# A change to a kernel

A Trainium2 kernel in raw Bass. Each change is traced through the code before it is run; then its result is given, and at the end why.

## The inputs

From the reference program:

~~~python
D_MODEL = 1024
BATCH = 1
SEQ = 1024
DEPTH = 1
DEC_BATCH = 1
DEC_SEQ = 256
PAST_LEN = 128
GRID_W = 64
D_MIX = D_MODEL
NA_HEADS = 8
NA_HEAD_DIM = D_MIX // 2 // NA_HEADS
NA_KH = 8
NA_KW = 16
DIFF_HEADS = 4
DIFF_HALF_DIM = D_MIX // 2 // DIFF_HEADS // 2
DIFF_V_DIM = 2 * DIFF_HALF_DIM
W_NA = NA_HEADS * NA_HEAD_DIM
W_DIFF = DIFF_HEADS * DIFF_V_DIM
D_IN = 3 * W_NA + 3 * W_DIFF
Q_BLOCK = 128
T5_BUCKETS = 32
T5_MAX_DIST = 128
N_EXPERTS = 16
CAPACITY_FACTOR = 2
D_EXPERT = 2816
EPS = 1e-6
kernel_name = 'hymba_na_diff_ec_encoder'
_drawn_inputs = setup_inputs
def setup_inputs(seed: int = 0) -> dict:
    key = jax.random.key(seed)
    ks = jax.random.split(key, 20)
    f32 = jnp.float32
    nrm = lambda k, shape, s: (jax.random.normal(k, shape, f32) * s)
    return {
        'x_prompt': nrm(ks[0], (BATCH, SEQ, D_MODEL), 1.0),
        'x_sample': nrm(ks[1], (DEC_BATCH, DEC_SEQ, D_MODEL), 1.0),
        'mix_norm_w': 1.0 + nrm(ks[2], (DEPTH, D_MODEL), 0.02),
        'w_in': nrm(ks[3], (DEPTH, D_MODEL, D_IN), D_MODEL ** -0.5),
        'na_rpb': nrm(ks[4], (DEPTH, NA_HEADS, 2 * NA_KH - 1, 2 * NA_KW - 1), 0.2),
        'na_norm_w': 1.0 + nrm(ks[5], (DEPTH, NA_HEAD_DIM), 0.02),
        't5_table': nrm(ks[6], (T5_BUCKETS, DIFF_HEADS), 0.2),
        'lambda_q1': nrm(ks[7], (DEPTH, DIFF_HALF_DIM), 0.1),
        'lambda_k1': nrm(ks[8], (DEPTH, DIFF_HALF_DIM), 0.1),
        'lambda_q2': nrm(ks[9], (DEPTH, DIFF_HALF_DIM), 0.1),
        'lambda_k2': nrm(ks[10], (DEPTH, DIFF_HALF_DIM), 0.1),
        'subln_w': 1.0 + nrm(ks[11], (DEPTH, DIFF_V_DIM), 0.02),
        'w_out': nrm(ks[12], (DEPTH, D_MIX, D_MODEL), D_MIX ** -0.5),
        'ffn_norm_w': 1.0 + nrm(ks[13], (DEPTH, D_MODEL), 0.02),
        'w_router': nrm(ks[14], (DEPTH, D_MODEL, N_EXPERTS), D_MODEL ** -0.5),
        'w_gate': nrm(ks[15], (DEPTH, N_EXPERTS, D_MODEL, D_EXPERT), D_MODEL ** -0.5),
        'w_up': nrm(ks[16], (DEPTH, N_EXPERTS, D_MODEL, D_EXPERT), D_MODEL ** -0.5),
        'w_down': nrm(ks[17], (DEPTH, N_EXPERTS, D_EXPERT, D_MODEL), D_EXPERT ** -0.5),
        'final_norm_w': 1.0 + nrm(ks[18], (D_MODEL,), 0.02),
    }
def setup_inputs(seed=0):
    import zlib
    import numpy as np
    out = dict(_drawn_inputs(seed))
    spreads = {}
    factors = {'na_norm_w': 3.61,
     'lambda_k1': 189.248,
     'lambda_q2': 6.619,
     'lambda_k2': 8.0,
     'subln_w': 5.106,
     'ffn_norm_w': 4.322,
     'final_norm_w': 24.401,
     'lambda_q1': 64.0}
    for name, (base, spread) in spreads.items():
        noise = np.random.default_rng([zlib.crc32(name.encode()), seed]).standard_normal(out[name].shape)
        drawn = base * np.exp(spread * noise) if base else spread * noise
        out[name] = __import__('jax').numpy.asarray(drawn.astype(out[name].dtype))
    for name, factor in factors.items():
        out[name] = (out[name] * factor).astype(out[name].dtype)
    return out
~~~

## The kernel

This version passes the check below. Parts that the changes do not touch are left out, as marked.

~~~python
import math
import numpy as np
import concourse.bass as bass
from concourse import mybir
from concourse.alu_op_type import AluOpType as ALU
F32 = mybir.dt.float32
F32R = mybir.dt.float32r
BF16 = mybir.dt.bfloat16
U32 = mybir.dt.uint32
ACT = mybir.ActivationFunctionType
AX_X = mybir.AxisListType.X
P = 128
D = 1024
KT = D // P
NPR, NSA = 1024, 256
T = NPR + NSA
TT = T // P
TPR = NPR // P
GW = 64
NA_H, NA_D, NA_KH, NA_KW = 8, 64, 8, 16
NDR, NDC = 2 * NA_KH - 1, 2 * NA_KW - 1
DF_H, DF_V = 4, 128
JOBS = 4
NE, FF = 16, 2816
FT = FF // P
CP, CS = 2 * NPR // NE, 2 * NSA // NE
CT = CP + CS
# ... lines 28 to 32 left out
UNITS = 2 * TT
PROJ = 4
STEP = UNITS + PROJ
# ... lines 36 to 61 left out
NA_TURN, NA_OUT, NA_F = na_fills()
DF_F = df_fills(TT)
U_V0 = 0
U_QK0 = U_V0 + 2 * TT
U_NA = U_QK0 + PROJ
U_V1 = U_NA + JOBS * STEP
U_DF = U_V1 + 2 * TT
U_WO = U_DF + (JOBS - 1) * STEP + UNITS
F_X = 0
F_NA = F_X + 2 * TT
F_DF = F_NA + JOBS * NA_F
# ... lines 73 to 80 left out
W_QKN, W_VB, W_QKD = 3, 7, 9
W_SLOT = [0, 1, 0, 0, 0, 0, 0, 1, 0, 1, 1, 1, 0, 1, 0, 1]
W_LOADS = [W_SLOT[:w + 1].count(W_SLOT[w]) for w in range(len(W_SLOT))]
GU = FT
# ... lines 85 to 88 left out
PARTS = 5
# ... lines 90 to 97 left out
class Own:
    def __init__(self, eng, sem):
        self.eng, self.sem, self.n, self.base = eng, sem, 0, 0
# ... lines 101 to 107 left out
    def end(self, turns):
        assert self.n - self.start == self.per, (self.n - self.start, self.per)
        self.n, self.base = self.start + turns * self.per, 0
def build(nc, x_prompt, x_sample, mix_norm_w, w_in, na_rpb, na_norm_w, t5_table, lambda_q1,
# ... lines 112 to 120 left out
    y_d = nc.dram_tensor("mixed", (T, D), F32).ap()
# ... lines 122 to 129 left out
    K = 1024
    BASE = (nc.sbuf_base + 63) // 64 * 64
    top = [0]
    def at(name, shape, dt, off):
        size = int(np.prod(shape[1:])) * (2 if dt == BF16 else 4)
        top[0] = max(top[0], off + size)
        return nc.alloc_sbuf_tensor_at(name, list(shape), dt, offset=BASE + off)
# ... lines 137 to 140 left out
    hT_h = at("hT_h", [P, KT, T], F32R, 0)
    hT_l = at("hT_l", [P, KT, T], F32R, 40 * K)
    qk_h = at("qk_h", [P, 2, T], F32R, 80 * K)
    qk_l = at("qk_l", [P, 2, T], F32R, 90 * K)
# ... lines 145 to 150 stand in the diff
    BT = at("BT", [P, 1920], F32, 152 * K)
    E = at("E", [P, 4, 1024], F32, 165 * K)
    PTs = at("PTs", [P, 2, 8, P], F32, 181 * K)
    o_all = at("o_all", [P, TT, P], F32, 189 * K)
    y_all = at("y_all", [P, TT, P], F32, 194 * K)
    Vj = at("Vj", [P, TT, P], F32, 199 * K)
    xin = [E[:, 0, :], E[:, 1, :], at("xin2", [P, D], F32, 189 * K)[:, :], at("xin3", [P, D], F32, 193 * K)[:, :]]
# ... lines 158 to 166 left out
    identf = after("identf", [P, P], F32)
# ... lines 168 to 172 left out
    lsum = after("lsum", [P, JOBS, TT, 2], F32)
    sso = after("sso", [P, TT, 2], F32)
    ca = after("ca", [P, 2 * TT], F32)
    cb = after("cb", [P, 2 * TT], F32)
    rl1 = after("rl1", [P, TT], F32)
    cf = after("cf", [P, TT], F32)
    half = after("half", [P, 4 * TT], F32)
    lam_s = after("lam_s", [P, 8], F32)
    naw = after("naw", [P, NA_D], F32)
    slw = after("slw", [P, DF_V], F32)
# ... lines 183 to 192 left out
    h2T = at("h2T", [P, KT, P], F32, 120 * K)
# ... lines 194 to 198 left out
    wrt = at("wrt", [P, KT, NE], F32, 76 * K)
    lg = at("lg", [P, 2, NE], F32, 76 * K + 512)
    eg = at("eg", [P, 2, NE], F32, 76 * K + 640)
    zer = at("zer", [P, NE], F32, 76 * K + 768)
    m8 = at("m8", [48, 8], F32, 76 * K + 832)
# ... lines 204 to 209 stand in the diff
    aff = after("aff", [P, TT, NE], F32)
    posm = after("posm", [P, TT, NE + 2], F32)
# ... lines 212 to 223 left out
    hx = at("hx", [P, FT, 2 * CT], F32R, 50 * K)
# ... lines 225 to 238 left out
    hh = at("hh", [P, 2, CT], F32, 124 * K + 256)
# ... lines 240 to 243 left out
    S = nc.alloc_psum_tensor("S", [P, 2, 1024], F32)
    PT = nc.alloc_psum_tensor("PT", [P, 2, 512], F32)
    O = nc.alloc_psum_tensor("O", [P, 512], F32)
    G = nc.alloc_psum_tensor("G", [P, 512], F32)
# ... lines 248 to 250 left out
    def sem(name):
        return nc.alloc_semaphore(name)
# ... lines 253 to 263 left out
    squared, rstd_ready, normed = sem("squared"), sem("rstd_ready"), sem("normed")
    turned, turned_hi, turned_copied = sem("turned"), sem("turned_hi"), sem("turned_copied")
    w_in_st = [sem("w_in_st0"), sem("w_in_st1")]
    w_rounded, w_split = sem("w_rounded"), sem("w_split")
    scores_ready, scores_read = sem("scores_ready"), sem("scores_read")
    proj_hi = sem("proj_hi")
    table_in, table_ready, te_clear = sem("table_in"), sem("table_ready"), sem("te_clear")
    vj_ready = sem("vj_ready")
# ... lines 272 to 282 stand in the diff
    wrt_in = sem("wrt_in")
    onehot_ready, idx_ps, idx_ready, idx_held = sem("onehot_ready"), sem("idx_ps"), sem("idx_ready"), sem("idx_held")
# ... lines 285 to 289 left out
    hidden_made, hidden_hi, hidden_ready, hidden_b = (sem("hidden_made"), sem("hidden_hi"),
                                                      sem("hidden_ready"), sem("hidden_b"))
# ... lines 292 to 314 left out
    def job(i):
        return slice(i, i + 1) if isinstance(i, int) else bass.ds(i, 1)
    with nc.Block() as block:
        @block.sync
        def _(sp):
# ... lines 320 to 331 left out
            def w_piece(w):
                w_slot_free(w)
                dst = w_st[:, W_SLOT[w], :].rearrange("p (k f) -> p k f", k=KT)
# ... lines 335 to 380 left out
            sp.wait_ge(scores_ready, U_DF + (JOBS - 1) * STEP)
            sp.dma_start(fwb[:, :], row_of_all(ffn_norm_w[0], D)).then_inc(wrt_in, 16)
            with nc.allow_non_contiguous_dma(reason="rows of 16 of the router"):
# ... lines 384 to 391 stand in the diff
                sp.dma_start(yt[:, t % 2, :], y_d[t * P:(t + 1) * P, :]).then_inc(y_in[t % 2], 16)
                sp.dma_start(xt[:, t % 2, :], x_rows(t)).then_inc(y_in[t % 2], 16)
            sp.wait_ge(w_split, NW + 4)
            with sp.Fori(0, NE) as e:
# ... lines 396 to 402 left out
            sp.dma_start(fnb[:, :], row_of_all(final_norm_w, D)).then_inc(fnb_in, 16)
# ... lines 404 to 414 left out
        def _(pe):
            pe.sem_inc(out_ready, 2)
            pe.sem_inc(pieces_done, NCV)
            def turn(f, blocks, src):
                reg, num = f
                for n in range(0, len(blocks), 4):
                    bank = (num + n // 4) % 2
                    if reg is not None:
# ... lines 423 to 425 left out
                    for m, b in enumerate(blocks[n:n + 4]):
                        mm = pe.transpose(PT[:, bank, m * P:(m + 1) * P], src(b), identf[:, :])
                    mm.then_inc(turned, 1)
            def three(out, lhs_h, lhs_l, rhs_h, rhs_l, first, last):
# ... lines 430 to 447 stand in the diff
                for c, ln in ([(0, 512), (512, 512)] if r % 2 == 0 else [(0, NSA)]):
                    for k in range(KT):
                        mm = three(S[:, r % 2, c:c + ln],
                                   w_h[:, k, i * P:(i + 1) * P], w_l[:, k, i * P:(i + 1) * P],
                                   hT_h[:, k, t0 + c:t0 + c + ln], hT_l[:, k, t0 + c:t0 + c + ln],
                                   k == 0, k == KT - 1)
                mm.then_inc(scores_ready, 1)
            def scores(n, u, t, hf, k0, chunks):
# ... lines 456 to 458 left out
                for at_, key, ln in chunks:
                    kk = slice(k0 + key, k0 + key + ln)
                    mm = three(S[:, u % 2, at_:at_ + ln], qk_h[rows, 0, q], qk_l[rows, 0, q],
                               qk_h[rows, 1, kk], qk_l[rows, 1, kk], True, True)
                mm.then_inc(scores_ready, 1)
            def values(o, par, fills_done, blocks, lhs, rhs, cols):
                pe.wait_ge(turned_copied, fills_done)
                pe.wait_ge(out_copied, o + (1 - O_DF))
                for m, b in enumerate(blocks):
                    mm = pe.matmul((O, G)[par][:, 0:cols], lhs(b), rhs(b),
                                   start=(m == 0), stop=(m == len(blocks) - 1))
                mm.then_inc(out_ready, 1)
            def na_values(i, t, hf, fills_done, keys, kt0):
                pe.wait_ge(turned_copied, fills_done)
                pe.wait_ge(oT_copied, i * TT + (t + 1))
                for b, n in enumerate(keys):
                    mm = pe.matmul((O, G)[t % 2][64 * hf:64 * hf + 64, 0:P],
                                   Vj[0:n, kt0 + b, 64 * hf:64 * hf + 64], PTs[0:n, hf, b, :],
                                   start=(b == 0), stop=(b == len(keys) - 1))
                mm.then_inc(out_ready, 1)
            pe.wait_ge(ident_ready, 1)
            def x_tile_turn(t):
                pe.wait_ge(normed, t + 1)
                turn((None, F_X + 2 * t), list(range(KT)), lambda b: xin[t % 4][:, b * P:(b + 1) * P])
            x_tile_turn(0)
            pe.wait_ge(w_split, 1)
            for t in range(TT):
# ... lines 486 to 492 stand in the diff
                project(U_QK0, r)
            with pe.Fori(0, JOBS) as i:
# ... lines 495 to 561 left out
            def wo_half(t, c):
                if c == 0:
                    pe.wait_ge(scores_read, U_WO + t - 1)
                    pe.wait_ge(turned_copied, wo_fill["y", t] + 2)
                cols = slice(c * 512, (c + 1) * 512)
                for k in range(KT):
                    mm = three(S[:, t % 2, cols], yT_h[:, t % 2, k, :], yT_l[:, t % 2, k, :],
                               wo_h[:, k, cols], wo_l[:, k, cols], k == 0, k == KT - 1)
                if c == 1:
                    mm.then_inc(scores_ready, 1)
            def router(t):
                pe.wait_ge(turned_copied, wo_fill["h", t] + 2)
# ... lines 574 to 606 stand in the diff
            mm.then_inc(selT_ps, 1)
            pe.wait_ge(selT_ready, 1)
# ... lines 609 to 612 left out
            def index_list(n):
# ... lines 614 to 617 left out
                for t in range(2):
                    mm = pe.matmul(O[0:CS, 8:8 + PARTS], ohs[:, t, :],
                                   NG[:, TPR + t, job(n - 1), 0:PARTS].rearrange("p a b -> p (a b)"),
                                   start=(t == 0), stop=(t == 1))
                mm.then_inc(idx_ps, 1)
            def x_turn(q):
                for m in range(2):
                    d = 2 * q + m
                    pe.transpose(PT[:, q % 2, m * CT:m * CT + CP], xe[:, d * P:(d + 1) * P], identf[:, :])
                    mm = pe.transpose(PT[:, q % 2, m * CT + CP:(m + 1) * CT], xes[:, d * P:(d + 1) * P],
# ... lines 628 to 641 left out
            with pe.Fori(0, NE) as e:
                pe.wait_ge(x_split, e * 4 + 4)
                pe.wait_ge(x_b, e * 4 + 4)
                for k in range(GU):
# ... lines 646 to 654 left out
                    for m in range(2):
                        f = slice(m * P, (m + 1) * P)
                        for kt in range(KT):
                            mm = low((Pg, Pu)[k % 2][m], wlk[:, kt, f], Xb[:, kt, :], kt == KT - 1)
# ... lines 659 to 666 left out
                for d in range(KT):
# ... lines 668 to 676 left out
                    for f0, f1 in ((0, FT - 2), (FT - 2, FT)) if d == 0 else ((0, FT),):
# ... lines 678 to 682 left out
                        for f in range(f0, f1):
                            mm = low(Pd[d % 2], wlk[:, f, :], hb[:, f, :], f == FT - 1)
# ... lines 685 to 688 left out
                    for q in ([(d - 3) // 2] if d in (3, 5) else [2, 3] if d == 7 else []):
                        pe.wait_ge(ysum_ready, e * KT + (2 + 2 * q + 2))
# ... lines 691 to 694 left out
                        for m in range(2):
                            src = yTe[:, (2 * q + m) % 4, :]
                            pe.transpose(PT[:, q % 2, m * P:(m + 1) * P], src[:, 0:CP], identf[:, :])
                            mm = pe.transpose(PT[0:CS, q % 2, 256 + m * P:256 + (m + 1) * P], src[:, CP:CT],
                                              identf[:, :])
                        mm.then_inc(yturned, 1)
        @block.scalar
        def _(act):
            act.sem_inc(out_copied, 2)
            act.sem_inc(oT_copied, 2)
            act.sem_inc(y_copied, 4)
            def w_round(w, i=None, slot=None):
# ... lines 707 to 713 stand in the diff
                               ACT.Copy).then_inc(w_rounded, 1)
            def h_round(t):
                for c in range(2):
                    f = F_X + 2 * t + c
                    act.wait_ge(turned, f + 1)
# ... lines 719 to 721 left out
            w_round(0)
            for t in range(TT):
                act.wait_ge(x_in[t % 4], 16 * (t // 4 + 1))
                if t >= 1:
                    act.wait_ge(squared, t)
# ... lines 727 to 738 stand in the diff
                act.wait_ge(scores_ready, n + (r + 1))
                act.activation(qk_h[:, i, t0:t0 + ln], S[:, r % 2, 0:ln], ACT.Copy,
# ... lines 741 to 743 left out
            def turned_copy(reg, num, o, slot, nb):
                act.wait_ge(out_ready, o + 1)
                for n in range(0, nb, 4):
                    m = min(4, nb - n)
                    act.wait_ge(turned, reg + (num + n // 4 + 1))
# ... lines 749 to 751 left out
            def out_copy(o, par, dst, cols, ss):
# ... lines 753 to 755 left out
                act.activation(dst, (O, G)[par][:, 0:cols], ACT.Copy).then_inc(out_copied, 1)
# ... lines 757 to 761 left out
            with act.Fori(0, JOBS) as i:
                n0, f0 = i * STEP + U_NA, i * NA_F
                def na_out(t):
# ... lines 765 to 773 left out
                    act.activation(o_all[:, t, :], PT[:, bank, 0:P], ACT.Copy).then_inc(turned_copied, 1)
                for s in range(STEP + 1):
# ... lines 776 to 780 left out
                    if s % 2 and s >= 5:
                        t = (s - 5) // 2
                        act.wait_ge(out_ready, i * UNITS + (2 * t + 4))
                        act.activation(oTs[:, t % 2, :], (O, G)[t % 2][:, 0:P], ACT.Copy).then_inc(oT_copied, 1)
# ... lines 785 to 787 left out
                        proj_round(n0 + UNITS, s - UNITS)
                    if s == 8:
# ... lines 790 to 796 stand in the diff
                def tcopy(t):
                    turned_copy(i * DF_F, F_DF + df_fills(t), i * TT + (O_DF + t), t % 2, df_keys(t)[1] // P)
                def ocopy(t):
                    out_copy(i * TT + (O_DF + t), t % 2, o_all[:, t, :], DF_V, sso[:, t, 0:1])
                for t in range(TT):
# ... lines 802 to 805 left out
                    if t == 3:
                        act.wait_ge(heads_normed, i + (JOBS + 1))
# ... lines 808 to 810 left out
                    if t == 1 and not last:
                        if i is not None and not isinstance(i, int):
                            act.wait_ge(scores_ready, n0)
# ... lines 814 to 831 left out
            def y_round(t):
                for c in range(2):
                    f = wo_fill["y", t] + c
                    act.wait_ge(turned, f + 1)
                    act.activation(yT_h[:, t % 2, 4 * c:4 * c + 4, :],
# ... lines 837 to 844 stand in the diff
                    act.activation(sq2[:, :], x2t[:, :], ACT.Square,
# ... lines 846 to 854 stand in the diff
                act.wait_ge(xturned, n)
                act.activation(X[:, 2 * q:2 * q + 2, 0:CT],
                               PT[:, q % 2, 0:2 * CT].rearrange("p (k n) -> p k n", k=2),
                               ACT.Copy).then_inc(x_hi, 1)
            def p_round(e, k, n):
                kk, w = k % NPC, 2048 if k % NPC < GU else PW
                loads = 16 * (NPC // NST * (k // NPC) + kk // NST + 1)
                act.wait_ge(stage_in[kk % NST], loads if e is None else e * (16 * (NPC // NST)) + loads)
                act.wait_ge(pieces_done, n + 1)
                act.activation(wh[:, kk % NCV, 0:w], stg[:, kk % NST, 0:w], ACT.Copy).then_inc(rounded, 1)
            act.wait_ge(scores_ready, U_WO + TT)
# ... lines 866 to 869 left out
            with act.Fori(0, NE) as e:
                for k in range(NPC + 1):
# ... lines 872 to 874 left out
                    if 0 <= j < GU:
                        bank, lo = ((Pg, glo), (Pu, ulo))[j % 2]
# ... lines 877 to 909 left out
        def _(dve):
# ... lines 911 to 914 left out
            for a, z, b in t5_runs():
                ins = dve.tensor_copy(t5_p[:, a:z], t5_s[:, b:b + 1].to_broadcast([DF_H, z - a]))
# ... lines 917 to 921 left out
            def w_lows(w, i=None):
# ... lines 923 to 929 stand in the diff
                dve.tensor_tensor(lo, w_st[:, slot, :].rearrange("p (k f) -> p k f", k=k), hi.bitcast(F32),
                                  ALU.subtract).then_inc(w_split, 1)
            def h_lows(t):
                for c in range(2):
                    f = F_X + 2 * t + c
                    dve.wait_ge(turned_hi, f + 1)
                    out = (slice(None), slice(4 * c, 4 * c + 4), slice(t * P, (t + 1) * P))
                    dve.tensor_tensor(hT_l[out], PT[:, f % 2, :].rearrange("p (k n) -> p k n", k=4),
                                      hT_h[out].bitcast(F32), ALU.subtract).then_inc(turned_copied, 1)
# ... lines 939 to 950 left out
            dve.tensor_scalar(mask[:, :], msk_w[:, 2, :], -MASKED, MASKED, ALU.mult, ALU.add).then_inc(mask_ready, 1)
            dve.wait_ge(const_dma, 16 * 7)
            for n in range(2):
                dve.tensor_tensor_reduce(lam_t[:, n, :], lam_v[:, 2 * n, :], lam_v[:, 2 * n + 1, :], 1.0, 0.0,
                                         ALU.mult, ALU.add, lam_s[:, n:n + 1]).then_inc(lam_sums, 1)
            w_lows(0)
            def v_tile_copy(t, n, half_):
                dve.wait_ge(scores_ready, n + 1)
                dve.tensor_copy(V[:, t, 256 * half_:256 * half_ + 256], S[:, n % 2, 0:256]).then_inc(scores_read, 1)
            for t in range(TT):
                dve.wait_ge(rstd_ready, t + 1)
                dve.scalar_tensor_tensor(xin[t % 4], xin[t % 4], rsx[:, t:t + 1], E[:, 3, :],
                                         ALU.mult, ALU.mult).then_inc(normed, 1)
                if t >= 1:
                    h_lows(t - 1)
                if t == 2:
# ... lines 967 to 981 stand in the diff
            own(dve.tensor_scalar(lam_s[:, 5:6], lam_s[:, 4:5], -LAMBDA_INIT, None, ALU.add))
            def proj_lows(n, n_hi, r):
                i, t0, ln = r // 2, (0, NPR)[r % 2], (NPR, NSA)[r % 2]
                dve.wait_ge(proj_hi, n_hi + (r + 1))
                dve.scalar_tensor_tensor(qk_l[:, i, t0:t0 + ln], S[:, r % 2, 0:ln], SCALE if i == 0 else 1.0,
                                         qk_h[:, i, t0:t0 + ln].bitcast(F32), ALU.mult,
                                         ALU.subtract).then_inc(scores_read, 1)
            for r in range(PROJ):
                proj_lows(U_QK0, 0, r)
            def bias_max(n, slot, src, bias, dst, col):
                dve.wait_ge(scores_ready, n + 1)
# ... lines 993 to 995 left out
            with dve.Fori(0, JOBS) as i:
                n0 = i * STEP + U_NA
                dve.wait_ge(table_ready, i + 1)
                for s in range(UNITS):
# ... lines 1000 to 1003 left out
                    else:
                        dve.wait_ge(turned, i * NA_F + (F_NA + na_turned(s - 4)))
# ... lines 1006 to 1014 left out
                    if s == 1:
                        dve.wait_ge(out_ready, i * UNITS + 2)
                        dve.wait_ge(scores_read, U_V0 + 2 * TT)
                        dve.tensor_copy(Vj[:, :, :], V[:, :, bass.ds(i * P, P)]).then_inc(vj_ready, 1)
                    if s == 8:
                        w_lows(W_QKN, i)
                for r in range(PROJ):
# ... lines 1022 to 1029 stand in the diff
                a = E[:, 2 * (t % 2), 0:nk]
                dve.wait_ge(exp_done, i * UNITS + (JOBS * UNITS + 2 * t + 2))
                own(dve.reciprocal(rl1[:, t:t + 1], lsum[:, job(i), t, 1:2].rearrange("p a c -> p (a c)")))
                own.wait()
                own(dve.tensor_scalar(cf[:, t:t + 1], rl1[:, t:t + 1],
                                      lsum[:, job(i), t, 0:1].rearrange("p a c -> p (a c)"), lam_s[:, 5:6],
                                      ALU.mult, ALU.mult))
                own.wait()
                dve.scalar_tensor_tensor(a, E[:, 2 * (t % 2) + 1, 0:nk], cf[:, t:t + 1], a,
                                         ALU.mult, ALU.add).then_inc(mixed, 1)
# ... lines 1040 to 1077 left out
            def y_lows(t):
                for c in range(2):
                    f = wo_fill["y", t] + c
                    dve.wait_ge(turned_hi, F_NA + 2 * t + c + 1)
                    out = (slice(None), t % 2, slice(4 * c, 4 * c + 4), slice(None))
                    dve.tensor_tensor(yT_l[out], PT[:, f % 2, :].rearrange("p (k n) -> p k n", k=4),
                                      yT_h[out].bitcast(F32), ALU.subtract).then_inc(turned_copied, 1)
            def affT_copy(t):
# ... lines 1086 to 1099 stand in the diff
                        dve.wait_ge(x2_stored, 16 * u)
# ... lines 1101 to 1108 left out
                    if u >= 1:
                        dve.wait_ge(turned, wo_fill["h", u - 1] + 2)
                        dve.wait_ge(h2_stored, 16 * u)
                    dve.scalar_tensor_tensor(h2t[:, :], x2t[:, :], rsx[:, TT + u:TT + u + 1], fwb[:, :],
                                             ALU.mult, ALU.mult).then_inc(h2_ready, 1)
                    for c in range(2):
                        f = wo_fill["h", u] + c
                        dve.wait_ge(turned, f + 1)
                        if u >= 1 and c == 0:
                            dve.wait_ge(logits_ready, u)
                        dve.tensor_copy(h2T[:, 4 * c:4 * c + 4, :],
# ... lines 1120 to 1137 stand in the diff
                own(dve.max(m8[rows, :], affT[rows, :]))
                own.wait()
# ... lines 1140 to 1142 left out
            dve.wait_ge(selT_ps, TT + 1)
            sps = S[:, 0, 0:TPR * 48].rearrange("p (t e) -> p t e", e=48)
# ... lines 1145 to 1152 left out
            dve.tensor_copy(cumT[:, TT - 1, :], selT[:, TPR, :]).then_inc(selT_ready, 1)
# ... lines 1154 to 1199 left out
            with dve.Fori(0, NE) as e:
                own.loop(e, FT)
                for k in range(NPC + 1):
                    j = k - 1
                    if 0 <= j < GU:
                        bank, lo = ((Pg, glo), (Pu, ulo))[j % 2]
                        for m in range(2):
                            f = j // 2 * 2 + m
                            dve.wait_ge(lows_copied, e * (2 * GU + KT) + (2 * j + m + 1))
                            if j % 2 == 0:
                                dve.tensor_tensor(gg[:, m, :], bank[m][:, 0:CT], lo[:, m, :],
                                                  ALU.add).then_inc(gate_added, 1)
                            else:
# ... lines 1213 to 1218 stand in the diff
                        d = j - GU
                        dve.wait_ge(lows_copied, e * (2 * GU + KT) + (2 * GU + d + 1))
                        dve.tensor_tensor(yTe[:, d % 4, :], Pd[d % 2][:, 0:CT], ylo[:, d % 2, :],
                                          ALU.add).then_inc(ysum_ready, 1)
# ... lines 1223 to 1234 stand in the diff
                        dve.wait_ge(idx_held, e + 1)
                        index_sum(e + 2)
                    if k == GU + 4:
                        onehots(e + 3)
                    for q in {GU: [0, 1], GU + 2: [2], GU + 3: [3]}.get(k, []):
                        x_lows(e * 4 + (4 + q + 1), q)
            own.end(NE)
            dve.wait_ge(fnb_in, 16)
            for t in range(TT):
                dve.wait_ge(fin_rstd, t + 1)
                dve.scalar_tensor_tensor(fin[:, t, :], fin[:, t, :], rsx[:, t:t + 1], fnb[:, :],
                                         ALU.mult, ALU.mult).then_inc(fin_ready, 1)
        @block.gpsimd
        def _(pool):
            own = Own(pool, pool_own)
            def stand():
                pool.sem_inc(pool_waits, 1)
            pool.sem_inc(heads_normed, 1)
# ... lines 1253 to 1281 left out
            pool.dma_start(bass.AP(Fs_d.tensor, Fs_d.offset,
                                   [[2 * NPR + P + 1, P], [P * (2 * NPR + P), DF_H], [1, 2 * NPR]]),
                           F_d.unsqueeze(0).to_broadcast([P, DF_H, 2 * NPR])).then_inc(Fs_out, 16)
# ... lines 1285 to 1289 left out
            def bias_tables(i):
# ... lines 1291 to 1295 left out
                stand()
# ... lines 1297 to 1299 left out
                stand()
                own(pool.memset(TI[0:GW, :, 8 * GW:9 * GW], MASKED))
# ... lines 1302 to 1321 stand in the diff
                own(pool.tensor_tensor(b, b, a, ALU.mult))
                own.wait()
# ... lines 1324 to 1342 stand in the diff
                bias_tables(i + 1)
                heads(i, i * NA_F + (F_NA + NA_F), NA_D)
                heads_scale(i + 2, NA_D, naw, bass.ds(i * P, P), i * 16 + 16)
            own.end(JOBS - 1)
# ... lines 1347 to 1358 stand in the diff
            own(pool.memset(posm[:, :, NE:NE + 2], 0.0))
            own(pool.iota(iotaS[:, :], [[1, P]], base=-10000, channel_multiplier=0,
# ... lines 1361 to 1385 left out
            def x_bf16(n, q):
                pool.wait_ge(x_hi, n)
                stand()
                pool.tensor_copy(Xb[:, 2 * q:2 * q + 2, :],
                                 X[:, 2 * q:2 * q + 2, 0:CT].bitcast(F32)).then_inc(x_b, 1)
# ... lines 1391 to 1393 left out
            with pool.Fori(0, NE) as e:
# ... lines 1395 to 1398 left out
                own(pool.tensor_copy(gate_c[0:CS, 1:2], gate_n[0:CS, 1:2]))
                own.wait()
# ... lines 1401 to 1407 stand in the diff
                for q in range(4):
                    x_bf16(e * 4 + (4 + q + 1), q)
                pool.wait_ge(y_copied, e * 4 + 8)
                stand()
# ... lines 1412 to 1443 left out
~~~

## The check

Each version is built for the chip and then run in the instruction-level simulator with its race detector on. The run must end, and the outputs must be finite and agree with the reference within bounds. A version can fail by a data race, a semaphore race, a deadlock, NaN or inf, wrong values, a read of memory that it has not written, or a refusal by the build. The simulator fills memory that was never written with NaN and refuses most reads of bytes that still belong to an earlier tile.

## Change 1, to the kernel above

~~~diff
--- before.py
+++ after.py
@@ -145,6 +145,8 @@
     V = at("V", [P, TT, 512], F32, 100 * K)
     w_h = at("w_h", [P, KT, 256], F32R, 120 * K)
     w_l = at("w_l", [P, KT, 256], F32R, 128 * K)
+    w_alt = {1: (at("w1_h", [P, KT, 256], F32R, 80 * K), at("w1_l", [P, KT, 256], F32R, 88 * K)),
+             W_VB + 1: (at("w2_h", [P, KT, 256], F32R, 165 * K), at("w2_l", [P, KT, 256], F32R, 173 * K))}
     w_st = at("w_st", [P, 2, 2048], F32, 136 * K)
     TE = at("TE", [P, 2, 16, GW], F32, 152 * K)
     TI = at("TI", [P, 2, 9 * GW], F32, 160 * K)
@@ -204,6 +206,7 @@
     selT = at("selT", [P, TT, NE], BF16, 77 * K)
     cumT = at("cumT", [P, TT, NE], BF16, 77 * K + 320)
     tri = at("tri", [P, P], BF16, 77 * K + 640)
+    lTs = at("lTs", [NE, P], F32, 78 * K + 128)
     one = at("one", [P, P], BF16, 77 * K + 896)
     g_rest = at("g_rest", [P, TT, NE], F32, 79 * K)
     place[0] = R0
@@ -272,11 +275,12 @@
     exp_done, mixed = sem("exp_done"), sem("mixed")
     out_ready, out_copied = sem("out_ready"), sem("out_copied")
     oT_copied = sem("oT_copied")
-    heads_normed, y_stored = sem("heads_normed"), sem("y_stored")
+    heads_normed, y_stored, y_rest_stored = sem("heads_normed"), sem("y_stored"), sem("y_rest_stored")
     y_in = [sem("y_in0"), sem("y_in1")]
     x2_ready, h2_ready, x2_stored, h2_stored = sem("x2_ready"), sem("h2_ready"), sem("x2_stored"), sem("h2_stored")
     ss2_ready, rs2_ready = sem("ss2_ready"), sem("rs2_ready")
     logits_ready, logits_neg, logits_exp = sem("logits_ready"), sem("logits_neg"), sem("logits_exp")
+    lT_copied, logits_turned = sem("lT_copied"), sem("logits_turned")
     aff_ready, affT_ready = sem("aff_ready"), sem("affT_ready")
     sel_ready, selT_ps, selT_ready, pos_ps = sem("sel_ready"), sem("selT_ps"), sem("selT_ready"), sem("pos_ps")
     ng_ready = sem("ng_ready")
@@ -384,8 +388,11 @@
                 sp.dma_start(wrt[:, :, :], wr.rearrange("(k p) e -> p k e", p=P)).then_inc(wrt_in, 16)
             for m in range(4):
                 wo_piece(m)
+            sp.wait_ge(scores_ready, U_WO)
             sp.wait_ge(y_stored, 16 * 2 * JOBS)
             for t in range(TT):
+                if t == TPR - 2:
+                    sp.wait_ge(y_rest_stored, 16)
                 if t >= 2:
                     sp.wait_ge(turned, wo_fill["y", t - 2] + 2)
                     sp.wait_ge(x2_ready, t - 1)
@@ -430,18 +437,19 @@
                 pe.matmul(out, lhs_h, rhs_h, start=first, stop=False)
                 pe.matmul(out, lhs_h, rhs_l, start=False, stop=False)
                 return pe.matmul(out, lhs_l, rhs_h, start=False, stop=last)
-            def v_tile(t, n):
+            def v_tile(w, t, n):
                 if n >= 2:
                     pe.wait_ge(scores_read, n - 1)
                 tok = slice(t * P, (t + 1) * P)
+                hi, lo = w_alt.get(w, (w_h, w_l))
                 for k in range(KT):
                     mm = three(S[:, n % 2, 0:256], hT_h[:, k, tok], hT_l[:, k, tok],
-                               w_h[:, k, :], w_l[:, k, :], k == 0, k == KT - 1)
+                               hi[:, k, :], lo[:, k, :], k == 0, k == KT - 1)
                 mm.then_inc(scores_ready, 1)
             def v_project(w, unit0):
                 pe.wait_ge(w_split, w + 1)
                 for t in range(TT):
-                    v_tile(t, unit0 + t)
+                    v_tile(w, t, unit0 + t)
             def project(n, r):
                 pe.wait_ge(scores_read, n + (r - 1))
                 i, t0 = r // 2, (0, NPR)[r % 2]
@@ -486,7 +494,7 @@
                 if t + 1 < TT:
                     x_tile_turn(t + 1)
                 pe.wait_ge(turned_copied, 2 * (t + 1))
-                v_tile(t, U_V0 + t)
+                v_tile(0, t, U_V0 + t)
             v_project(1, U_V0 + TT)
             pe.wait_ge(w_split, 3)
             for r in range(PROJ):
@@ -574,33 +582,39 @@
                 if t == 0:
                     pe.wait_ge(wrt_in, 32)
                 else:
-                    pe.wait_ge(logits_neg, t)
+                    pe.wait_ge(lT_copied, t)
                 for k in range(KT):
-                    mm = pe.matmul(G[:, 0:NE], h2T[:, k, :], wrt[:, k, :],
+                    mm = pe.matmul(G[0:NE, 0:P], wrt[:, k, :], h2T[:, k, :],
                                    start=(k == 0), stop=(k == KT - 1))
                 mm.then_inc(logits_ready, 1)
+            def logits_turn(t):
+                pe.wait_ge(lT_copied, t + 1)
+                if t >= 1:
+                    pe.wait_ge(affT_ready, t)
+                pe.transpose(O[:, 0:NE], lTs[:, :], identf[0:NE, 0:NE]).then_inc(logits_turned, 1)
             def aff_turn(t):
                 pe.wait_ge(aff_ready, t + 1)
                 if t >= 1:
                     pe.wait_ge(affT_ready, t)
-                pe.transpose(O[0:NE, 0:P], aff[:, t, :], identf[:, :]).then_inc(selT_ps, 1)
+                pe.transpose(O[0:NE, 256:256 + P], aff[:, t, :], identf[:, :]).then_inc(selT_ps, 1)
             pe.wait_ge(w_split, NW + 4)
             y_turn(0)
-            for t in range(TT + 1):
+            for t in range(TT + 2):
                 if t < TT:
                     wo_half(t, 0)
-                if t >= 1:
+                if t >= 2:
+                    logits_turn(t - 2)
+                if 1 <= t <= TT:
                     pe.wait_ge(h2_ready, t)
                     turn((None, wo_fill["h", t - 1]), list(range(KT)), lambda b: h2t[:, b * P:(b + 1) * P])
                 if t + 1 < TT:
                     y_turn(t + 1)
                 if t < TT:
                     wo_half(t, 1)
-                if t >= 1:
+                if 1 <= t <= TT:
                     router(t - 1)
                 if t >= 2:
                     aff_turn(t - 2)
-            aff_turn(TT - 1)
             pe.wait_ge(sel_ready, 1)
             for t in range(TPR):
                 mm = pe.transpose(S[:, 0, t * 48:(t + 1) * 48], sel[:, t * P:(t + 1) * P], identf[0:48, 0:48])
@@ -707,7 +721,7 @@
                 slot = W_SLOT[w]
                 act.wait_ge(w_in_st[slot], 32 * W_LOADS[w] if i is None else i * 32 + 32 * W_LOADS[w])
                 if w < NW:
-                    dst, k = w_h[:, :, :], KT
+                    dst, k = w_alt.get(w, (w_h,))[0][:, :, :], KT
                 else:
                     dst, k = wo_h[:, 2 * (w - NW):2 * (w - NW) + 2, :], 2
                 act.activation(dst, w_st[:, slot, :].rearrange("p (k f) -> p k f", k=k),
@@ -727,12 +741,12 @@
                 act.activation(E[:, 2, :], xin[t % 4], ACT.Square, accum_out=ssx[:, t:t + 1]).then_inc(squared, 1)
                 if t >= 1:
                     h_round(t - 1)
+                if t == 7:
+                    w_round(1)
             h_round(TT - 1)
             act.wait_ge(lam_sums, 2)
             act.activation(lam_s[:, 2:4], lam_s[:, 0:2], ACT.Exp).then_inc(lam_exp, 1)
             act.wait_ge(scores_ready, U_V0 + TT)
-            w_round(1)
-            act.wait_ge(scores_ready, U_V0 + 2 * TT)
             w_round(2)
             def proj_round(n, r):
                 i, t0, ln = r // 2, (0, NPR)[r % 2], (NPR, NSA)[r % 2]
@@ -790,7 +804,7 @@
                         w_round(W_QKN, i)
             act.wait_ge(scores_ready, U_V1)
             w_round(W_VB)
-            act.wait_ge(scores_ready, U_V1 + TT)
+            act.wait_ge(turned, F_DF)
             w_round(W_VB + 1)
             def df_body(i, last):
                 n0 = i * STEP + U_DF
@@ -837,8 +851,8 @@
                                    PT[:, f % 2, :].rearrange("p (k n) -> p k n", k=4),
                                    ACT.Copy).then_inc(turned_hi, 1)
             y_round(0)
-            for t in range(TT + 1):
-                if t >= 1:
+            for t in range(TT + 2):
+                if 1 <= t <= TT:
                     act.wait_ge(x2_ready, t)
                     if t >= 2:
                         act.wait_ge(ss2_ready, t - 1)
@@ -846,9 +860,9 @@
                                    accum_out=ssx[:, TT + t - 1:TT + t]).then_inc(ss2_ready, 1)
                 if t + 1 < TT:
                     y_round(t + 1)
-                if t >= 1:
-                    act.wait_ge(logits_neg, t)
-                    u = t - 1
+                if t >= 2:
+                    u = t - 2
+                    act.wait_ge(logits_neg, u + 1)
                     act.activation(eg[:, u % 2, :], lg[:, u % 2, :], ACT.Exp, scale=-1.0,
                                    bias=nmax[:, u:u + 1], accum_out=lsum[:, 0, u, 0:1]).then_inc(logits_exp, 1)
             def x_round(n, q):
@@ -923,7 +937,8 @@
                 slot = W_SLOT[w]
                 dve.wait_ge(w_rounded, w + 1 if i is None else i + (w + 1))
                 if w < NW:
-                    hi, lo, k = w_h[:, :, :], w_l[:, :, :], KT
+                    (hi, lo), k = w_alt.get(w, (w_h, w_l)), KT
+                    hi, lo = hi[:, :, :], lo[:, :, :]
                 else:
                     rows = slice(2 * (w - NW), 2 * (w - NW) + 2)
                     hi, lo, k = wo_h[:, rows, :], wo_l[:, rows, :], 2
@@ -967,15 +982,17 @@
                     dve.wait_ge(F_out, 16)
                 if t >= 2:
                     v_tile_copy(t - 2, U_V0 + t - 2, 0)
+                if t == 7:
+                    w_lows(1)
             h_lows(TT - 1)
             v_tile_copy(TT - 2, U_V0 + TT - 2, 0)
             v_tile_copy(TT - 1, U_V0 + TT - 1, 0)
-            def v_copy(unit0, half_):
+            def v_copy(unit0, half_, w=None):
                 for t in range(TT):
                     v_tile_copy(t, unit0 + t, half_)
-            w_lows(1)
-            v_copy(U_V0 + TT, 1)
-            w_lows(2)
+                    if w and t == 1:
+                        w_lows(w)
+            v_copy(U_V0 + TT, 1, 2)
             dve.wait_ge(lam_exp, 1)
             own(dve.tensor_tensor(lam_s[:, 4:5], lam_s[:, 3:4], lam_s[:, 2:3], ALU.subtract))
             own.wait()
@@ -1022,8 +1039,7 @@
                     proj_lows(n0 + UNITS, i * PROJ + PROJ, r)
             w_lows(W_VB)
             dve.wait_ge(vj_ready, JOBS)
-            v_copy(U_V1, 0)
-            w_lows(W_VB + 1)
+            v_copy(U_V1, 0, W_VB + 1)
             v_copy(U_V1 + TT, 1)
             def mix(i, t):
                 nk = df_keys(t)[1]
@@ -1086,14 +1102,14 @@
                 dve.wait_ge(selT_ps, t + 1)
                 r0, c0 = (0, t) if t < TPR else (32, t - TPR)
                 dve.tensor_copy(affT[r0:r0 + NE, c0 * P:(c0 + 1) * P],
-                                O[0:NE, 0:P]).then_inc(affT_ready, 1)
+                                O[0:NE, 256:256 + P]).then_inc(affT_ready, 1)
             own(dve.memset(affT[:, :], 0.0))
             own(dve.memset(zer[:, :], 0.0))
             own.wait()
             y_lows(0)
-            for t in range(TT + 1):
+            for t in range(TT + 2):
                 u = t - 1
-                if t >= 1:
+                if 1 <= t <= TT:
                     dve.wait_ge(scores_ready, U_WO + t)
                     dve.wait_ge(y_in[u % 2], 32 * (u // 2 + 1))
                     if u >= 1:
@@ -1120,18 +1136,21 @@
                                         PT[:, f % 2, :].rearrange("p (k n) -> p k n", k=4)).then_inc(turned_copied, 1)
                 if t + 1 < TT:
                     y_lows(t + 1)
-                if t >= 1:
-                    dve.wait_ge(logits_ready, t)
-                    dve.tensor_tensor_reduce(lg[:, u % 2, :], G[:, 0:NE], zer[:, :],
+                if t >= 2:
+                    u = t - 2
+                    dve.wait_ge(logits_turned, u + 1)
+                    dve.tensor_tensor_reduce(lg[:, u % 2, :], O[:, 0:NE], zer[:, :],
                                              -1.0, BIG, ALU.add, ALU.min, nmax[:, u:u + 1]).then_inc(logits_neg, 1)
-                    dve.wait_ge(logits_exp, t)
+                    dve.wait_ge(logits_exp, u + 1)
                     own(dve.reciprocal(rl1[:, u:u + 1], lsum[:, 0, u, 0:1]))
                     own.wait()
                     dve.tensor_scalar(aff[:, u, :], eg[:, u % 2, :], rl1[:, u:u + 1], None,
                                       ALU.mult).then_inc(aff_ready, 1)
+                if 1 <= t <= TT:
+                    dve.wait_ge(logits_ready, t)
+                    dve.tensor_copy(lTs[:, :], G[0:NE, 0:P]).then_inc(lT_copied, 1)
                 if t >= 2:
                     affT_copy(t - 2)
-            affT_copy(TT - 1)
             dve.wait_ge(affT_ready, TT)
             for r in range(CP // 8):
                 rows = slice(0, 48 if r < CS // 8 else NE)
@@ -1213,6 +1232,8 @@
                                 own(dve.tensor_tensor(uu[:, m, :], bank[m][:, 0:CT], lo[:, m, :], ALU.add))
                                 own.wait()
                                 dve.wait_ge(silu_done, e * FT + (f + 1))
+                                if f >= 2:
+                                    dve.wait_ge(hidden_ready, e * FT + (f - 1))
                                 dve.tensor_tensor(hh[:, m, :], sg[:, m, :], uu[:, m, :],
                                                   ALU.mult).then_inc(hidden_made, 1)
                     elif j >= GU:
@@ -1223,12 +1244,6 @@
                     early = k == GU
                     if k < NPC and not early:
                         p_lows(k + 2, e * NPC + (k + 2))
-                    if 0 <= j < GU and j % 2:
-                        for m in range(2):
-                            f = j // 2 * 2 + m
-                            dve.wait_ge(hidden_hi, e * FT + (f + 1))
-                            dve.tensor_tensor(hx[:, f, CT:2 * CT], hh[:, m, :], hx[:, f, 0:CT].bitcast(F32),
-                                              ALU.subtract).then_inc(hidden_ready, 1)
                     if early:
                         p_lows(k + 2, e * NPC + (k + 2))
                     if k == 10:
@@ -1302,20 +1317,19 @@
                 own(pool.memset(TI[GW:P, :, 0:GW], MASKED))
                 own.wait()
                 pool.sem_inc(table_ready, 1)
-            def heads(j, done, wide):
-                n = 2 * TT if wide == NA_D else TT
-                if wide == NA_D:
-                    ls = lsum[:, job(j), :, :].rearrange("p a t c -> p (a t c)")
-                    so = sso[:, :, :].rearrange("p t c -> p (t c)")
-                else:
-                    ls = lsum[:, job(j), :, 0:1].rearrange("p a t c -> p (a t c)")
-                    so = sso[:, :, 0]
-                a, b = ca[:, 0:n], cb[:, 0:n]
-                o = o_all[:, :, :].rearrange("p t (h d) -> p (t h) d", d=wide)
-                y = y_all[:, :, :].rearrange("p t (h d) -> p (t h) d", d=wide)
+            def heads(j, done, wide, t0=0, t1=TT):
+                n = (t1 - t0) * P // wide
+                ls = lsum[:, job(j), t0:t1, 0:P // wide].rearrange("p a t c -> p (a t) c")
+                so = sso[:, t0:t1, 0:P // wide]
+                a = ca[:, 0:n].rearrange("p (t c) -> p t c", c=P // wide)
+                b = cb[:, 0:n].rearrange("p (t c) -> p t c", c=P // wide)
+                minus_half = half[:, 0:n].rearrange("p (t c) -> p t c", c=P // wide)
+                minus_one = half[:, 2 * TT:2 * TT + n].rearrange("p (t c) -> p t c", c=P // wide)
+                o = o_all[:, t0:t1, :].rearrange("p t (h d) -> p (t h) d", d=wide)
+                y = y_all[:, t0:t1, :].rearrange("p t (h d) -> p (t h) d", d=wide)
                 pool.wait_ge(turned_copied if wide == NA_D else out_copied, done)
                 stand()
-                own(pool.tensor_tensor(a, ls, half[:, 2 * TT:2 * TT + n], ALU.pow))
+                own(pool.tensor_tensor(a, ls, minus_one, ALU.pow))
                 own.wait()
                 own(pool.tensor_tensor(b, so, a, ALU.mult))
                 own.wait()
@@ -1324,19 +1338,21 @@
                 stand()
                 own(pool.tensor_scalar(b, b, 1.0 / wide, EPS, ALU.mult, ALU.add))
                 own.wait()
-                own(pool.tensor_tensor(b, b, half[:, 0:n], ALU.pow))
+                own(pool.tensor_tensor(b, b, minus_half, ALU.pow))
                 own.wait()
                 own(pool.tensor_tensor(a, a, b, ALU.mult))
                 own.wait()
-                pool.tensor_tensor(y, o, a.unsqueeze(2).to_broadcast([P, n, wide]), ALU.mult).then_inc(heads_normed, 1)
-            def heads_scale(normed, wide, w, cols, stored):
-                n = 2 * TT if wide == NA_D else TT
-                y = y_all[:, :, :].rearrange("p t (h d) -> p (t h) d", d=wide)
+                pool.tensor_tensor(y, o, ca[:, 0:n].unsqueeze(2).to_broadcast([P, n, wide]), ALU.mult).then_inc(heads_normed, 1)
+            def heads_scale(normed, wide, w, cols, stored, t0=0, t1=TT):
+                n = (t1 - t0) * P // wide
+                y = y_all[:, t0:t1, :].rearrange("p t (h d) -> p (t h) d", d=wide)
                 pool.wait_ge(heads_normed, normed)
                 own(pool.tensor_tensor(y, y, w[:, :].unsqueeze(1).to_broadcast([P, n, wide]), ALU.mult))
                 own.wait()
-                pool.dma_start(y_d[:, cols].rearrange("(t p) c -> p t c", p=P), y_all[:, :, :]).then_inc(y_stored, 16)
-                pool.wait_ge(y_stored, stored)
+                pool.dma_start(y_d[t0 * P:t1 * P, cols].rearrange("(t p) c -> p t c", p=P),
+                               y_all[:, t0:t1, :]).then_inc(y_rest_stored if t0 else y_stored, 16)
+                if stored is not None:
+                    pool.wait_ge(y_stored, stored)
             bias_tables(0)
             with pool.Fori(0, JOBS - 1) as i:
                 own.loop(i, 5 + 6 + 1)
@@ -1347,12 +1363,16 @@
             j = JOBS - 1
             heads(j, F_NA + JOBS * NA_F, NA_D)
             heads_scale(j + 2, NA_D, naw, slice(j * P, (j + 1) * P), 16 * JOBS)
-            with pool.Fori(0, JOBS) as i:
+            with pool.Fori(0, JOBS - 1) as i:
                 own.loop(i, 6 + 1)
                 heads(i, i * TT + (TT + 2), DF_V)
                 heads_scale(i + (JOBS + 2), DF_V, slw, bass.ds(i * P + 512, P), i * 16 + 16 * (JOBS + 1))
-            own.end(JOBS)
+            own.end(JOBS - 1)
+            for n, (t0, t1) in enumerate(((0, TPR - 2), (TPR - 2, TT))):
+                heads(j, j * TT + (t1 + 2), DF_V, t0, t1)
+                heads_scale(2 * JOBS + n + 1, DF_V, slw, slice(512 + j * P, D), None, t0, t1)
             pool.wait_ge(y_stored, 16 * 2 * JOBS)
+            pool.wait_ge(y_rest_stored, 16)
             pool.wait_ge(scores_read, U_WO)
             own(pool.memset(tri[:, :], 1.0))
             own(pool.memset(one[:, :], 1.0))
@@ -1401,7 +1421,8 @@
                 pool.sem_inc(idx_held, 1)
                 for f in range(FT):
                     pool.wait_ge(hidden_hi, e * FT + (f + 1))
-                    stand()
+                    pool.tensor_tensor(hx[:, f, CT:2 * CT], hh[:, f % 2, :], hx[:, f, 0:CT].bitcast(F32),
+                                       ALU.subtract).then_inc(hidden_ready, 1)
                     pool.tensor_copy(hb[:, f, :], hx[:, f, 0:CT].bitcast(F32)).then_inc(hidden_b, 1)
                     if f == 11:
                         gather(e + 2)
~~~

### Trace

1. Hunks in order.
 - `w_alt`: piece 1 at 80K-96K, piece `W_VB+1`=8 at 165K-181K.
 - `lTs`: [16,128] F32 at 78K+128.
 - New semaphores `y_rest_stored`, `lT_copied`, `logits_turned`.
 - SP: waits on `scores_ready` U_WO, and on `y_rest_stored` before tile 6.
 - PE: `v_tile` takes the piece; the router output becomes G[0:16,0:128]; `logits_turn` writes O[:,0:16]; `aff_turn` moves to O[0:16,256:384]; the loop gains a trip.
 - ACT and DVE: earlier rounds and lows of pieces 1, 2, 8; same added trip.
 - DVE: a `hidden_ready` wait before `hh`; the subtract leaves for Pool.
 - Pool: `heads` over tile ranges, last job split 0..5 and 6..9; Pool does the hidden subtract.

2. Piece 1 memory. `w1_h` covers 80K-88K and `w1_l` 88K-96K, over `qk_h` (80K-90K) and `qk_l` (90K-100K). Can `qk` be written while piece 1 is read? `proj_round` waits `scores_ready, n + (r + 1)` with n=U_QK0=20, so 21 for r=0. PE increments in order, and matmuls complete in program order, so 21 follows all twenty V tiles. `proj_lows` waits `proj_hi`. The overlap is ordered. Setup data in unseen lines at 80K cannot be judged.

3. Timing of pieces 1 and 2. ACT does `w_round(1)` at t=7 after `h_round(6)`; DVE does `w_lows(1)` at t=7 after its `normed` 8. Does a cycle form? `h_round(6)` needs tile 6 turned, which needs `normed` 7, already issued by DVE. None forms. Piece 2 writes `w_h` after `scores_ready` U_V0+TT=10, so piece 0 has been read; piece 1 lies elsewhere. `w_lows(2)` sits after copy 1 of the second half, waits `w_rounded` 3, and needs no later copy. `w_split` still rises 1, 2, 3.

4. Piece 8 in E. E is 165K-181K exactly. ACT waits `turned, F_DF`, the count of all neighbourhood turns, so PE reads of E are complete and the exponentials that fed them precede. Its low part follows `w_rounded` 9. Differential scores first count above U_V1+20, hence after all piece-8 tiles on PE; DVE's next E write waits for those. `w_slot` 0 and `W_LOADS` are unchanged. Ordered.

5. `lTs` bytes. `tri` ends at 77K+896, `one` at 78K+128, `lTs` at 78K+640, `g_rest` starts at 79K. The region was `hT_l`; its last projection precedes the output scores on PE. DVE writes `lTs` after `logits_ready`. No overlap is printed.

6. Router shapes. lhsT `wrt[:,k,:]` is [128,16], rhs `h2T[:,k,:]` is [128,128], so the output is [16,128] in one bank. The transpose takes [16,128] with a 16x16 identity to O[:,0:16]. Logits keep token rows. The values are the same sums.

7. Banks O and G over trips.
 - Trip 1: PE `router(0)`, DVE copies G to `lTs` (`lT_copied` 1).
 - Trip 2: PE `logits_turn(0)` waits 1; DVE reduces O, waits `logits_exp` 1, makes `aff` 0, then copies tile 1's G after `logits_turned` 1 has freed `lTs`; then `affT_copy(0)`. PE's `router(1)` waits `lT_copied` 1; `aff_turn(0)` waits `aff_ready` 1, after the read of O[:,0:16].
 - Trip 3: `logits_turn(1)` waits `lT_copied` 2 and `affT_ready` 1, so both reads of O have ended.
 - Last trip, 11: `logits_turn(9)`, `aff_turn(9)`, `affT_copy(9)`; `affT_ready` reaches 10.
 The Trainium skill's PSUM page makes any same-bank, same-quadrant concurrency an error; each PE write here waits for the preceding DVE read.

8. Can the delayed trips deadlock? PE's `logits_turn(t-2)` precedes the h turn and `y_turn(t+1)`; it needs only DVE work of trip t-1. DVE in trip t does x2, h, `y_lows(t+1)`, reduce. ACT does square, `y_round(t+1)`, exp. Each waits on earlier PE work. The fill order h(t-1), y(t+1) is unchanged. No cycle.

9. Split store counts. `y_stored`: 4 neighbourhood + 3 differential + part one = 8 x 16 = 128 = `16 * 2 * JOBS`. `y_rest_stored` reaches 16. `heads_normed`: 1+4+3=8, then 9 and 10, matching `2 * JOBS + n + 1`. The waits `out_copied` 3·10+8 and 3·10+12 count two initial increments, so tiles 0..5 and 0..9. ACT's wait at job 3 is 3+5=8, met before part one. SP reads rows of tiles 0..5 first, and tile 6 after the rest.

10. Range views. For wide=128, n is 10, and 6 and 4 in the last job's two parts; `ls`, `so`, `a`, `b` are [P,n,1]; for 64, [P,10,2], n=20. `half[20:20+n]` stays in bounds. Own count is six plus one. Part two rewrites `ca` after `heads_normed` 9, so the earlier read is done; its `y_all` tiles are disjoint from the DMA's.

11. Earlier start of the output phase. Do `yt` and `xt` loads overwrite something in use? Their addresses are left out; the new `scores_ready, U_WO` wait covers score operands, but `o_all` and `y_all` stay live in part two. The addresses of `x2t`, `h2t`, `aff` are also unprinted. `lsum[:,0,...]` written by ACT differs from job 3's slice, and `rl1` belongs to DVE.

12. Hidden subtract on Pool. All operands are SBUF, legal for GpSimd. Pool waits `hidden_hi` f+1, hence ACT has read `hh` and DVE has made it. DVE writes `hh[:, m]` for f≥2 after `hidden_ready` f-1, the increment of f-2, the same slot. For f=0, 1 of the next expert nothing is waited; is slot 0 still read? DVE first added the down products (`lows_copied`), whose PE matmuls read the whole of `hx` including the low half Pool writes; PE's wait lies in left-out lines.

13. Cycle between DVE and Pool? `gather(e + 2)` stands at Pool f=11. DVE's `index_sum(e + 2)` is at k=10, after f=8, 9, which need `hidden_ready` 7 and 8: Pool f=6, 7. DVE f=12, 13 need 11 and 12, incremented before the gather. `idx_held` is raised before Pool's f loop. Removal of `stand()` leaves the wait directly before an engine instruction, as `heads_scale` has. Numbers and counts agree at FT=22.

14. Weighing: no printed line yields a fault. The riskiest new access is Pool's late read of `hh` against DVE's rewrite, closed by `dve.wait_ge(hidden_ready, e * FT + (f - 1))`. Remaining doubt is the unprinted addresses of step 11, which would give a data race. A pass is expected.

Verdict before the run: it passes the check (chance of passing: 75 in 100).

### Result

The version passed the check.

## Why change 1 passed

A near version failed with a semaphore race:

~~~text
SemaphoreRace: Pool (I-9679) increments semaphore 144:y_stored from 128 to 144 and is not ordered after SP (I-253)'s wait for it >= 128, which can be met by Pool (I-9659) (incremented it to 128) and also by this update: on hardware the wait may pass after either.
~~~

From that version to this one:

~~~diff
--- before.py
+++ after.py
@@ -276,5 +276,5 @@
     out_ready, out_copied = sem("out_ready"), sem("out_copied")
     oT_copied = sem("oT_copied")
-    heads_normed, y_stored = sem("heads_normed"), sem("y_stored")
+    heads_normed, y_stored, y_rest_stored = sem("heads_normed"), sem("y_stored"), sem("y_rest_stored")
     y_in = [sem("y_in0"), sem("y_in1")]
     x2_ready, h2_ready, x2_stored, h2_stored = sem("x2_ready"), sem("h2_ready"), sem("x2_stored"), sem("h2_stored")
@@ -393,5 +393,5 @@
             for t in range(TT):
                 if t == TPR - 2:
-                    sp.wait_ge(y_stored, 16 * (2 * JOBS + 1))
+                    sp.wait_ge(y_rest_stored, 16)
                 if t >= 2:
                     sp.wait_ge(turned, wo_fill["y", t - 2] + 2)
@@ -1351,5 +1351,5 @@
                 own.wait()
                 pool.dma_start(y_d[t0 * P:t1 * P, cols].rearrange("(t p) c -> p t c", p=P),
-                               y_all[:, t0:t1, :]).then_inc(y_stored, 16)
+                               y_all[:, t0:t1, :]).then_inc(y_rest_stored if t0 else y_stored, 16)
                 if stored is not None:
                     pool.wait_ge(y_stored, stored)
@@ -1372,5 +1372,6 @@
                 heads(j, j * TT + (t1 + 2), DF_V, t0, t1)
                 heads_scale(2 * JOBS + n + 1, DF_V, slw, slice(512 + j * P, D), None, t0, t1)
-            pool.wait_ge(y_stored, 16 * (2 * JOBS + 1))
+            pool.wait_ge(y_stored, 16 * 2 * JOBS)
+            pool.wait_ge(y_rest_stored, 16)
             pool.wait_ge(scores_read, U_WO)
             own(pool.memset(tri[:, :], 1.0))
~~~

The easiest place to break was the split of the last job's store. SP waits on `y_stored` for 16 * 2 * JOBS = 128 before it loads the first six tiles, and the second part's increment must either come after that wait or after the increments it counts, or go to another semaphore.

In the near version both parts incremented `y_stored`. Part one took it to 128 and part two to 144, with no wait on `y_stored` between them, since `stored` is None for both. The message names exactly this: Pool's increment from 128 to 144 is not ordered after SP's wait for >= 128, which part one's increment or that later update can meet. Two DMAs in flight shared one count. The Trainium skill's DMA page warns that a later DMA's early engine completions can fill such a count, so SP could load tiles whose store had not landed.

In this version `then_inc(y_rest_stored if t0 else y_stored, 16)` gives part two its own semaphore. Then 4 + 3 + 1 = 8 stores bring `y_stored` to 128 and nothing raises it further. Tile 6 onward is gated by `sp.wait_ge(y_rest_stored, 16)`, and Pool waits for both counts before its memsets. The rule comes from the message, and the DMA page supports it.

On a chip. No chip run of this version is shown, and a pass in the simulator leaves that open.

The trace in hindsight. The forecast was right. Step 9 decided it: it recounted `y_stored` to 128 and `y_rest_stored` to 16, though it did not ask what a shared semaphore would do, and step 14 named the Pool read of `hh` as the riskiest access instead. The result settles, for the simulator, the doubt of step 11 about unprinted addresses. It also settles step 12's doubt about the next expert's writes to `hh`. Steps 2, 11 and 12 rested in part on left-out lines.

To carry over. When a store is split into two DMAs that may both be in flight, check that a wait for the first part's count cannot be met by the second part's increments; here a semaphore per part ensured that.
